# A change to a kernel

A Trainium2 kernel in raw Bass for eight cores. Each change is traced through the code before it is run; then its result is given, and at the end why.

## The inputs

From the reference program:

~~~python
D_MODEL = 1024
BATCH = 8
SEQ = 2048
DEPTH = 4
GRID_W = 64
CTX_LEN = 256
N_MIXERS = 3
Q_BLOCK = 128
ROPE_THETA = 10000.0
LN_EPS = 1e-5
RMS_EPS = 1e-6
NEG_INF = -1e30
A_HEADS = 8
A_KV_HEADS = 2
A_HEAD_DIM = 128
B_HEADS = 16
B_KV_HEADS = 4
B_HEAD_DIM = 64
WINDOW = 128
C_HEADS = 8
C_HEAD_DIM = 64
N_GROUPS = 4
EXPERTS_PER_GROUP = 8
EXPERT_FF = 512
TOP_K = 2
N_A = (DEPTH + 2) // 3
N_B = (DEPTH + 1) // 3
N_C = DEPTH // 3
DEEPNORM_ALPHA = (2.0 * DEPTH) ** 0.25
DEEPNORM_BETA = (8.0 * DEPTH) ** -0.25
kernel_name = 'hybrid_diffusion_backbone'
def setup_inputs(seed: int = 0) -> dict:
    key = jax.random.key(seed)
    ks = iter(jax.random.split(key, 32))
    D = D_MODEL
    def nrm(shape, scale):
        return jax.random.normal(next(ks), shape, jnp.float32) * scale
    a_qkv = (A_HEADS + 2 * A_KV_HEADS) * A_HEAD_DIM
    b_qkv = (B_HEADS + 2 * B_KV_HEADS) * B_HEAD_DIM
    c_qkv = 3 * 2 * C_HEADS * C_HEAD_DIM
    n_exp = N_GROUPS * EXPERTS_PER_GROUP
    return {
        'x': nrm((BATCH, SEQ, D), 1.0),
        'c': nrm((BATCH, D), 1.0),
        'ctx': nrm((BATCH, CTX_LEN, D), 1.0),
        'c_ctx': nrm((D,), 1.0),
        'w_mod': nrm((DEPTH, D, 6 * D), 0.5 * D ** -0.5),
        'b_mod': nrm((DEPTH, 6 * D), 0.02),
        'ln_gain': 1.0 + nrm((DEPTH, 2, D), 0.02),
        'ln_bias': nrm((DEPTH, 2, D), 0.02),
        'a_w_qkv': nrm((N_A, D, a_qkv), D ** -0.5),
        'a_q_gain': 1.0 + nrm((N_A, A_HEAD_DIM), 0.02),
        'a_k_gain': 1.0 + nrm((N_A, A_HEAD_DIM), 0.02),
        'a_w_o': nrm((N_A, A_HEADS * A_HEAD_DIM, D), DEEPNORM_BETA * (A_HEADS * A_HEAD_DIM) ** -0.5),
        'b_w_qkv': nrm((N_B, D, b_qkv), D ** -0.5),
        'b_sink': nrm((N_B, B_HEADS), 0.5),
        'b_w_o': nrm((N_B, B_HEADS * B_HEAD_DIM, D), DEEPNORM_BETA * (B_HEADS * B_HEAD_DIM) ** -0.5),
        'c_w_qkv': nrm((N_C, D, c_qkv), D ** -0.5),
        'c_lam_q1': nrm((N_C, C_HEAD_DIM), 0.1),
        'c_lam_k1': nrm((N_C, C_HEAD_DIM), 0.1),
        'c_lam_q2': nrm((N_C, C_HEAD_DIM), 0.1),
        'c_lam_k2': nrm((N_C, C_HEAD_DIM), 0.1),
        'c_subln_gain': 1.0 + nrm((N_C, 2 * C_HEAD_DIM), 0.02),
        'c_w_o': nrm((N_C, 2 * C_HEADS * C_HEAD_DIM, D), DEEPNORM_BETA * (2 * C_HEADS * C_HEAD_DIM) ** -0.5),
        'moe_w_group': nrm((DEPTH, D, N_GROUPS), D ** -0.5),
        'moe_b_group': nrm((DEPTH, N_GROUPS), 0.01),
        'moe_w_expert': nrm((DEPTH, D, n_exp), D ** -0.5),
        'moe_b_expert': nrm((DEPTH, n_exp), 0.01),
        'moe_w_gate': nrm((DEPTH, N_GROUPS, EXPERTS_PER_GROUP, D, EXPERT_FF), D ** -0.5),
        'moe_w_up': nrm((DEPTH, N_GROUPS, EXPERTS_PER_GROUP, D, EXPERT_FF), D ** -0.5),
        'moe_w_down': nrm((DEPTH, N_GROUPS, EXPERTS_PER_GROUP, EXPERT_FF, D), DEEPNORM_BETA * EXPERT_FF ** -0.5),
    }
~~~

## The kernel

This version passes the check below. Parts that the changes do not touch are left out, as marked.

~~~python
import contextlib
import itertools
import math
import numpy as np
import concourse.bass as bass
import concourse.mybir as mybir
from concourse.bass_utils import run_bass_kernel_spmd
F32 = mybir.dt.float32
BF16 = mybir.dt.bfloat16
I32 = mybir.dt.int32
AF = mybir.ActivationFunctionType
ALU = mybir.AluOpType
AX = mybir.AxisListType
D = 1024
SEQ = 2048
NCTX = 256
NT = SEQ + NCTX
NTILE = NT // 128
DEPTH = 4
ALPHA = (2.0 * DEPTH) ** 0.25
LN_EPS = 1e-5
RMS_EPS = 1e-6
THETA = 10000.0
ST = [(0, 512), (512, 512), (1024, 512), (1536, 512), (2048, 256)]
DMA_RING = 8
RING_OF = {"conv": 6}
def ring_len(name):
    return RING_OF.get(name, DMA_RING)
MAXB = 67
WSLOT = 12288
NSLOT = 6
DIRECT = (2, 5)
CONV_US = 10.0
class _Op:
    __slots__ = ("eng", "fn", "deps", "dma", "sig", "dsem", "dval", "idx", "bg", "ring", "reg")
    def __init__(self, eng, fn, deps, dma, idx, ring):
        self.ring = ring
        self.reg = None
        self.eng = eng
        self.fn = fn
        self.deps = deps
        self.dma = dma
        self.sig = 0
        self.dsem = None
        self.dval = 0
        self.idx = idx
        self.bg = False
class Prog:
    ENGS = ("pe", "act", "dve", "pool", "sp")
    def __init__(self, nc):
        self.nc = nc
        self.ops = []
        self.last_w = {}
        self.readers = {}
        self.dma_hist = {}
        self.last_on = {}
        self.bar = {}
        self.cur = None
    def add(self, eng, fn, r=(), w=(), dma=False, bg=False, ring=None):
        deps = set()
        for b in r:
            lw = self.last_w.get(b)
            if lw is not None:
                deps.add(lw)
        for b in w:
            lw = self.last_w.get(b)
            if lw is not None:
                deps.add(lw)
            for x in self.readers.get(b, ()):
# ... lines 70 to 73 left out
        ring = ring or eng
        op = _Op(eng, fn, deps, dma, idx, ring)
        op.bg = bg
# ... lines 77 to 92 left out
    def barrier(self):
        s = set(self.last_on.values())
        for h in self.dma_hist.values():
            s |= {d for d in h[-DMA_RING:] if not self.ops[d].bg}
        for e in self.ENGS:
            self.bar[e] = set(s) | self.bar.get(e, set())
    def pe(self, fn, r=(), w=()):
        return self.add("pe", fn, r, w)
    def act(self, fn, r=(), w=()):
        return self.add("act", fn, r, w)
    def dve(self, fn, r=(), w=()):
        return self.add("dve", fn, r, w)
    def pool(self, fn, r=(), w=()):
        return self.add("pool", fn, r, w)
    def dma(self, eng, fn, r=(), w=(), bg=False, ring=None):
        return self.add(eng, fn, r, w, dma=True, bg=bg, ring=ring)
    def emit(self):
# ... lines 110 to 140 left out
        with contextlib.ExitStack() as es:
            csem = {e: es.enter_context(nc.semaphore("s_" + e)) for e in self.ENGS}
            dsem = {}
            for e in dcount:
                for k in range(min(ring_len(e), dcount[e])):
                    dsem[(e, k)] = es.enter_context(nc.semaphore("d_%s_%d" % (e, k)))
            block = es.enter_context(nc.Block())
            by_eng = {e: [op for op in ops if op.eng == e] for e in self.ENGS}
            def run(engname, eng):
                waited = {}
                held = {}
                def waits(deps, known):
                    for d in sorted(deps):
                        dop = ops[d]
                        if dop.dma:
                            sem, val, key = dsem[dop.dsem], dop.dval, ("d",) + dop.dsem
                        else:
                            sem, val, key = csem[dop.eng], dop.sig, ("c", dop.eng)
                        if known.get(key, 0) >= val:
                            continue
                        known[key] = val
                        eng.wait_ge(sem, val)
                def one(op, known):
                    waits([d for d in op.deps if ops[d].dma or op.dma or not (ops[d].eng == "pe" and engname == "pe")], known)
                    ins = op.fn(eng)
                    if op.dma:
                        ins.then_inc(dsem[op.dsem], 16)
                    elif op.sig:
                        ins.then_inc(csem[engname], 1)
# ... lines 170 to 213 left out
            def _(eng):
                run("pe", eng)
            @block.scalar
            def _(eng):
                run("act", eng)
            @block.vector
            def _(eng):
                run("dve", eng)
            @block.gpsimd
            def _(eng):
                run("pool", eng)
            @block.sync
            def _(eng):
                run("sp", eng)
def _consts():
    ident = np.eye(128, dtype=np.float32)
    def rmat(hd):
        nf = hd // 4
        R = np.zeros((128, 128), np.float32)
        for b in range(0, 128, hd):
            for ax in range(2):
                o = b + ax * 2 * nf
                for f in range(nf):
                    R[o + f, o + nf + f] = -1.0
                    R[o + nf + f, o + f] = 1.0
        return np.ascontiguousarray(R.T)
    def tab(hd):
        nf = hd // 4
        t = np.arange(SEQ)
# ... lines 243 to 261 left out
    aux = np.zeros((128, 384), np.float32)
# ... lines 263 to 273 left out
INPUT_SHAPES = {
# ... lines 275 to 285 left out
def build_nc(n_layers=DEPTH):
    nc = bass.Bass("TRN2", target_bir_lowering=False)
    I = {k: nc.dram_tensor(k, v, F32, kind="ExternalInput").ap() for k, v in INPUT_SHAPES.items()}
    out = nc.dram_tensor("out", [SEQ, D], F32, kind="ExternalOutput").ap()
    xs = nc.dram_tensor("xs_scr", [NT, D], F32, kind="Internal").ap()
    md = nc.dram_tensor("md_scr", [4, 2, 6 * D], F32, kind="Internal").ap()
    hd_ = nc.dram_tensor("h_scr", [NT, D], BF16, kind="Internal").ap()
    ys = nc.dram_tensor("y_scr", [MAXB * 128, D], F32, kind="Internal").ap()
    wc = [nc.dram_tensor("wc_scr%d" % k, [32, 128, WSLOT], BF16, kind="Internal").ap() for k in range(n_layers)]
    base = [16512]
    def alloc(name, shape, dt, off=None):
        nbytes = int(np.prod(shape[1:])) * (2 if dt == BF16 else 4)
        if off is None:
            off = base[0]
            base[0] += (nbytes + 63) // 64 * 64
        return nc.alloc_sbuf_tensor_at(name, shape, dt, offset=off)
# ... lines 302 to 315 left out
    aux = alloc("aux", [128, 384], F32)
# ... lines 317 to 320 left out
    btab = alloc("btab", [1, 68, 4], I32)
# ... lines 322 to 325 left out
    KB = 1024
# ... lines 327 to 337 left out
    WBASE = W0
# ... lines 339 to 349 left out
    xT = [alloc("xT%d" % i, [128, 8, 128], BF16, M0 + 8 * KB + 2 * KB * i) for i in range(2)]
    sil = [alloc("sil%d" % i, [128, 512], F32, M0 + 12 * KB + 2 * KB * i) for i in range(2)]
    hid = [alloc("hid%d" % i, [128, 4, 128], BF16, M0 + 16 * KB + KB * i) for i in range(2)]
    hidT = [alloc("hidT%d" % i, [128, 4, 128], BF16, M0 + 18 * KB + KB * i) for i in range(2)]
# ... lines 354 to 365 left out
    S = [alloc("S%d" % i, [128, 512], F32, M0 + 18 * KB + 2 * KB * i) for i in range(4)]
# ... lines 367 to 376 left out
    psall = nc.alloc_psum_tensor("psall", [128, 4096], F32)
    ps = [psall[:, i * 512:(i + 1) * 512] for i in range(8)]
    PS = ["ps%d" % i for i in range(8)]
    P = Prog(nc)
# ... lines 381 to 392 left out
        def __init__(self, chunks, bufs):
            self.q, self.bufs, self.loaded, self.done, self.late = list(chunks), bufs, 0, 0, []
            self.fill()
        def fill(self):
            while self.loaded < len(self.q) and self.loaded < self.done + len(self.bufs):
                i, j = self.q[self.loaded]
                b = self.bufs[self.loaded % len(self.bufs)]
                z = mcnt[0] % 8
                mcnt[0] += 1
                mz[(i, j)] = z
                P.dma("sp", lambda e, i=i, j=j, z=z: e.dma_start(out=bm[z][:], in_=I["b_mod"][i:i + 1, j * 512:(j + 1) * 512].broadcast_to([2, 512])), w=["bm%d" % z])
                P.dma("sp", lambda e, i=i, j=j, b=b: e.dma_start(
                    out=wm[b][:], in_=I["w_mod"][i][:, j * 512:(j + 1) * 512].rearrange("(c p) n -> p c n", p=128)), w=["wm%d" % b])
                self.loaded += 1
# ... lines 407 to 420 left out
        def add(self):
            for i, j, z, pb, pn in self.late:
                P.dve(lambda e, z=z, pb=pb: e.tensor_tensor(out=m_sb[z % 4][:], in0=pb[0:2, :], in1=bm[z][:], op=ALU.add), r=[pn, "bm%d" % z], w=["m_sb%d" % (z % 4)])
                P.dma("sp", lambda e, i=i, j=j, z=z: e.dma_start(out=md[i][:, j * 512:(j + 1) * 512], in_=m_sb[z % 4][:]), r=["m_sb%d" % (z % 4)], w=["md%d_%d" % (i, j)])
            self.late = []
    mcnt, mz = [0], {}
    def mdn(i, v):
        return ["md%d_%d" % (i, 2 * v), "md%d_%d" % (i, 2 * v + 1)]
# ... lines 429 to 433 left out
    def bcast_row(dst_ap, src_row, name, r=()):
        P.dma("sp", lambda e: e.dma_start(out=dst_ap, in_=src_row.rearrange("(o n) -> o n", o=1).broadcast_to([128, src_row.shape[0]])), r=r, w=[name])
    def load_mod(i):
        for slot, (v, row) in enumerate([(0, 0), (1, 0), (0, 1), (1, 1)]):
            P.dma("sp", lambda e, slot=slot, v=v, row=row: e.dma_start(
                out=modT[:, slot, :], in_=md[i][row, v * D:(v + 1) * D].rearrange("(c p) -> p c", p=128)),
                r=mdn(i, v), w=["modT%d" % slot])
        for slot in (1, 3):
            P.dve(lambda e, slot=slot: e.tensor_scalar(out=modT[:, slot, :], in0=modT[:, slot, :], scalar1=1.0,
                                                       scalar2=None, op0=ALU.add), r=["modT%d" % slot], w=["modT%d" % slot])
    def load_gate(i, v):
        for row in range(2):
            bcast_row(gb[:, row, :], md[i][row, v * D:(v + 1) * D], "gb%d" % row, r=mdn(i, v))
    def load_ln(i, j):
        bcast_row(lnp[:, 0, :], I["ln_gain"][i, j, :], "lnp0")
        bcast_row(lnp[:, 1, :], I["ln_bias"][i, j, :], "lnp1")
    def ln_stats(t, src, nm_src):
        o, z = 32 * (t % 2), "_%d" % (t % 2)
        st6 = rscr[:, o:o + 12].rearrange("p (a b) -> p a b", a=2)
        for h in range(2):
            P.dve(lambda e, h=h: e.bn_stats(out=st6[:, h, :], in_=src[:, h * 512:(h + 1) * 512]), r=[nm_src], w=["st6" + z])
        P.dve(lambda e: e.bn_aggr(out=rscr[:, o + 12:o + 14], in_=rscr[:, o:o + 12]), r=["st6" + z], w=["mv" + z])
        P.act(lambda e: e.activation(out=rscr[:, o + 14:o + 15], in_=rscr[:, o + 13:o + 14], func=AF.Ln, bias=small[:, 0:1], scale=1.0),
              r=["mv" + z, "small"], w=["sd" + z])
        P.act(lambda e: e.activation(out=rscr[:, o + 15:o + 16], in_=rscr[:, o + 14:o + 15], func=AF.Exp, scale=-0.5), r=["sd" + z], w=["rstd" + z])
    def ln_apply(t, src, dst, nm_src, nm_dst):
        o, z = 32 * (t % 2), "_%d" % (t % 2)
        P.dve(lambda e: e.scalar_tensor_tensor(out=dst, in0=src, scalar=rscr[:, o + 12:o + 13], in1=lnp[:, 0, :],
                                               op0=ALU.subtract, op1=ALU.mult), r=[nm_src, "mv" + z, "lnp0"], w=[nm_dst])
        P.dve(lambda e: e.scalar_tensor_tensor(out=dst, in0=dst, scalar=rscr[:, o + 15:o + 16], in1=lnp[:, 1, :],
                                               op0=ALU.mult, op1=ALU.add), r=[nm_dst, "rstd" + z, "lnp1"], w=[nm_dst])
    def build_hT_tile(src, nm_src, t, sc_slot, sh_slot, pb2, n_act):
# ... lines 466 to 470 left out
        for c in range(8):
# ... lines 472 to 474 left out
            if c < n_act:
                P.act(lambda e, pin=pin, dst=dst, c=c: e.activation(out=dst, in_=pin, func=AF.Identity,
                                                                    scale=modT[:, sc_slot, c:c + 1],
                                                                    bias=modT[:, sh_slot, c:c + 1]),
                      r=[PS[pb2 + c // 4], "modT%d" % sc_slot, "modT%d" % sh_slot], w=["hT_%d_%d" % (t, c // 4)])
            else:
                P.dve(lambda e, pin=pin, dst=dst, c=c: e.tensor_scalar(out=dst, in0=pin, scalar1=modT[:, sc_slot, c:c + 1],
                                                                       scalar2=modT[:, sh_slot, c:c + 1], op0=ALU.mult,
                                                                       op1=ALU.add),
                      r=[PS[pb2 + c // 4], "modT%d" % sc_slot, "modT%d" % sh_slot], w=["hT_%d_%d" % (t, c // 4)])
    def hT_names(t0, n):
        return ["hT_%d_%d" % (t, z) for t in range(t0 // 128, (t0 + n) // 128) for z in range(2)]
    def wsrc_of(i):
        return [I["moe_w_gate"][i].rearrange("g e (p c) n -> (g e) p (c n)", c=8),
                I["moe_w_up"][i].rearrange("g e (p c) n -> (g e) p (c n)", c=8),
                I["moe_w_down"][i].rearrange("g e (p c) n -> (g e) p (c n)", c=4)]
    KCOLS = {0: 1536, 1: 1536, 2: 3072}
    wq_s = [None] + [nc.dram_tensor("wq_scr%d" % k, [128, 8 * KCOLS[k % 3]], BF16, kind="Internal").ap() for k in range(1, n_layers)]
    wo_s = [None] + [nc.dram_tensor("wo_scr%d" % k, [128, 8 * D], BF16, kind="Internal").ap() for k in range(1, n_layers)]
    cvq = []
    for i_ in range(n_layers):
        if i_:
            wi = [I["a_w_qkv"], I["b_w_qkv"], I["c_w_qkv"]][i_ % 3][i_ // 3].rearrange("(c p) n -> p c n", p=128)
            wo_i = [I["a_w_o"], I["b_w_o"], I["c_w_o"]][i_ % 3][i_ // 3].rearrange("(c p) n -> p c n", p=128)
            nk = KCOLS[i_ % 3]
            for c in range(0, 8, 2):
                cvq.append((i_ - 1, wq_s[i_][:, c * nk:(c + 2) * nk].rearrange("p (c n) -> p c n", c=2), wi[:, c:c + 2, :], "wqs%d" % i_))
            for c in range(0, 8, 4):
                cvq.append((i_ - 1, wo_s[i_][:, c * D:(c + 4) * D].rearrange("p (c n) -> p c n", c=4), wo_i[:, c:c + 4, :], "wos%d" % i_))
        for ex in range(NSLOT, 32):
            for q in range(0 if ex % NSLOT in DIRECT else 3):
                cvq.append((i_, wc[i_][ex][:, q * 4096:(q + 1) * 4096], wsrc_of(i_)[q][ex], "wc_%d_%d" % (i_, ex)))
    cvt = [0.0]
    def conv_one():
        _, dst, src, nm = cvq.pop(0)
        P.dma("pool", lambda e: e.dma_start(out=dst, in_=src), w=[nm + "_%d" % len(cvq)], bg=True, ring="conv")
        cvn.setdefault(nm, []).append(nm + "_%d" % len(cvq))
    cvn = {}
    def conv_time(i, us):
        cvt[0] += us
        while cvt[0] >= CONV_US:
            cvt[0] -= CONV_US
            conv_some(i, 1)
    def conv_some(i, k):
        for _ in range(k):
            if cvq and cvq[0][0] <= i + 1:
                conv_one()
    def conv_upto(i, ex):
        while cvq and cvq[0][0] <= i and (cvq[0][3][1] != "c" or int(cvq[0][3].split("_")[2]) <= ex):
            conv_one()
    nblk = [0]
    def gather_tile(t):
        k = t % 4
        for q in range(2):
            P.dma("pool", lambda e, q=q: e.indirect_dma_start(
                out=yg[:, k, q, :], out_offset=None, in_=ys,
                in_offset=bass.IndirectOffsetOnAxis(ap=dest[:, q, t:t + 1], axis=0)),
                r=["dest"] + ["ys_%d" % b for b in range(nblk[0])], w=["yg%d_%d" % (k, q)])
    def load_x1(t):
        P.dma("sp", lambda e: e.dma_start(out=cx[t % 5][:], in_=xs[t * 128:(t + 1) * 128, :]), r=["xs_%d" % t], w=["cx%d" % (t % 5)])
# ... lines 535 to 555 left out
    def layer(i):
# ... lines 557 to 559 left out
        n_tok_tiles = NTILE if need_ctx else 16
# ... lines 561 to 575 left out
        def x_load(t):
            if i == 0:
                src_d = I["x"][t * 128:(t + 1) * 128, :] if t < 16 else I["ctx"][(t - 16) * 128:(t - 15) * 128, :]
            else:
                src_d = xs[t * 128:(t + 1) * 128, :]
            P.dma("sp", lambda e: e.dma_start(out=xt[t % 4][:], in_=src_d), r=["xs_%d" % t], w=["xt%d" % (t % 4)])
        def p1a_a(t):
            if i == 0:
                for u in ([0, 1, 2] if t == 0 else [t + 2]):
                    if u < NTILE:
                        x_load(u)
            else:
                combine_tile(t)
                ln_stats(t, cx[t % 5][:], "cx%d" % (t % 5))
        def p1a_n(t):
            s = t % 4
            if i > 0:
                ln_apply(t, cx[t % 5][:], xt[s][:], "cx%d" % (t % 5), "xt%d" % s)
                P.dma("sp", lambda e, s=s, t=t: e.dma_start(out=xs[t * 128:(t + 1) * 128, :], in_=xt[s][:]),
                      r=["xt%d" % s], w=["xs_%d" % t])
        def p1a_b(t):
            s = t % 4
            lat = t < 16
            build_hT_tile(xt[s][:], "xt%d" % s, t, 1 if lat else 3, 0 if lat else 2, 2 * (t % 2), 4 if i == 0 else 8)
# ... lines 600 to 652 left out
        def nS():
            sidx[0] = (sidx[0] + 1) % 4
            return S[sidx[0]], "S%d" % sidx[0]
        def nB():
            bidx[0] = (bidx[0] + 1) % 6
            return Bs[bidx[0]], "B%d" % bidx[0]
        wcnt = [0]
        def load_wchunk(cols_list):
            s = wcnt[0] % 4
            wcnt[0] += 1
            for (d0, s0, n) in cols_list:
                P.dma("sp" if i else "pool", lambda e, s=s, d0=d0, s0=s0, n=n: e.dma_start(
                    out=wring[s][:, :, d0:d0 + n], in_=wqkv[:, :, s0:s0 + n]), r=cvn.get("wqs%d" % i, []),
                    w=["wring%d%s" % (s, "b" if d0 else "")])
            return wring[s], "wring%d" % s
# ... lines 668 to 730 left out
        def names_fm(nm, c, t0, n):
            res = []
            for (a, b) in ST:
                if a < t0 + n and t0 < a + b:
                    res.append("%s_%d_%d" % (nm, c, a))
            return res
        def plan(g):
            if kind == 0:
                ch = [([(0, (4 * g + j) * 128, 128)], qT, 4 * g + j, "qT", "A_q") for j in range(4)]
                ch.append(([(0, 1024 + g * 128, 128)], kT, 0, "kT", "A_k"))
            elif kind == 1:
                ch = [([(0, (4 * g + j) * 128, 128)], qT, 4 * g + j, "qT", "rope") for j in range(4)]
                ch += [([(0, 1024 + (2 * g + j) * 64, 64), (64, 1024 + (2 * g + j) * 64, 64)], kT, j, "kT", "rope") for j in range(2)]
            else:
                ch = [([(0, (4 * g + j) * 128, 128)], qT, 4 * g + j, "qT", "rope") for j in range(4)]
                ch += [([(0, 1024 + (4 * g + j) * 128, 128)], kT, j, "kT", "rope") for j in range(4)]
            return ch
        vcols, vsrc0, vstep = ((128, 1280, 128), (128, 1280, 128), (512, 2048, 512))[kind]
        def load_wv(g):
            vsrc = vsrc0 + g * vstep
            P.dma("sp" if i else "pool", lambda e: e.dma_start(
                out=wv[:, :, 0:vcols], in_=wqkv[:, :, vsrc:vsrc + vcols]), r=cvn.get("wqs%d" % i, []), w=["wv"])
        ahead = [load_wchunk(c[0]) for c in plan(0)[0:3]]
        for g in range(2):
# ... lines 755 to 784 left out
            def attend(groups, qk_fn, pv_fn, z_on, n, obanks, zbank, out_fn, us):
                conv_time(i, us)
                G = len(groups)
# ... lines 788 to 836 left out
                def z_fin():
                    if kind == 0 and G > 1:
                        P.dve(lambda e: e.tensor_tensor(out=za[:, 0, 0:n], in0=za[:, 0, 0:n], in1=za[:, 1, 0:n], op=ALU.add), r=[zan], w=[zan])
                        P.pe(lambda e: e.matmul(ps[zbank][:, 0:n], lhsT=ones_f[:], rhs=za[:, 0, 0:n], start=False, stop=True),
                             r=[zan, "ones_f"], w=[PS[zbank]])
# ... lines 842 to 858 left out
            def run_pend():
                run_late()
                for zf, fn in pend:
                    zf()
                    x = fn()
                    if x is not None:
                        late.append(x)
                pend.clear()
            def run_late():
                for x in late:
                    x()
                late.clear()
# ... lines 871 to 884 left out
                        def out_fn(h=h, t0=t0, n=n, ob=ob, zb=zb, qn=qn):
                            def fin():
                                rz, rzn = nS()
                                P.act(lambda e: e.activation(out=rz[:, 0:n], in_=ps[zb][:, 0:n], func=AF.Ln), r=[PS[zb]], w=[rzn])
                                P.act(lambda e: e.activation(out=rz[:, 0:n], in_=rz[:, 0:n], func=AF.Exp, scale=-1.0), r=[rzn], w=[rzn])
                                return lambda: P.dve(lambda e: e.tensor_tensor(out=qT[:, h, t0:t0 + n], in0=ps[ob][:, 0:n], in1=rz[:, 0:n], op=ALU.mult),
                                                     r=[PS[ob], rzn], w=[qn])
                            return fin
# ... lines 893 to 912 left out
                        def out_fn(qc=qc, t0=t0, n=n, obs=obs, qn=qn):
                            for m in range(2):
                                h = 2 * qc + m
                                ph = 64 * m
                                zs, zsn = nS()
                                P.act(lambda e, m=m, h=h, zs=zs: e.activation(out=zs[64:128, 0:n], in_=ps[obs[m]][64:128, 0:n], func=AF.Ln,
                                                                              bias=esb[64:128, h:h + 1], scale=1.0), r=[PS[obs[m]], "esb"], w=[zsn])
                                P.act(lambda e, zs=zs: e.activation(out=zs[64:128, 0:n], in_=zs[64:128, 0:n], func=AF.Exp, scale=-1.0), r=[zsn], w=[zsn])
                                P.dve(lambda e, m=m, ph=ph, zs=zs: e.tensor_tensor(out=qT[ph:ph + 64, qc, t0:t0 + n], in0=ps[obs[m]][0:64, 0:n],
                                                                                   in1=zs[64:128, 0:n], op=ALU.mult), r=[PS[obs[m]], zsn], w=[qn])
# ... lines 923 to 944 left out
                            def fin():
                                P.act(lambda e: e.activation(out=S0[:, 0:n], in_=ps[zb][:, 0:n], func=AF.Ln), r=[PS[zb] + "_0", PS[zb] + "_1"], w=["S0"])
                                P.act(lambda e: e.activation(out=S0[:, 0:n], in_=S0[:, 0:n], func=AF.Exp, scale=-1.0), r=["S0"], w=["S0"])
                                for u in range(2):
                                    P.dve(lambda e, u=u: e.tensor_copy(out=S1[64 * u:64 * u + 64, 0:n], in_=S0[64 - 64 * u:128 - 64 * u, 0:n]), r=["S0"], w=["S1"])
                                for u, (ra, rb) in enumerate(((S0, S1), (S1, S0))):
                                    P.dve(lambda e, u=u, ra=ra: e.tensor_tensor(out=S2[64 * u:64 * u + 64, 0:n], in0=S2[64 * u:64 * u + 64, 0:n],
                                                                                in1=ra[64 * u:64 * u + 64, 0:n], op=ALU.mult), r=["S2", "S0", "S1"], w=["S2"])
                                    P.pool(lambda e, u=u, rb=rb: e.tensor_tensor(out=S3_[64 * u:64 * u + 64, 0:n], in0=S3_[64 * u:64 * u + 64, 0:n],
                                                                                 in1=rb[64 * u:64 * u + 64, 0:n], op=ALU.mult), r=["S3", "S0", "S1"], w=["S3"])
                                P.dve(lambda e: e.tensor_tensor(out=qT[:, h, t0:t0 + n], in0=S2[:, 0:n], in1=S3_[:, 0:n], op=ALU.add),
                                      r=["S2", "S3"], w=[qn])
# ... lines 957 to 1011 left out
        def p3_ln(t):
            nm = "xr%d" % (t % 4)
            ln_apply(t, xr[t % 4][:], xr[t % 4][:], nm, nm)
            P.dma("sp", lambda e: e.dma_start(out=xs[t * 128:(t + 1) * 128, :], in_=xr[t % 4][:]), r=[nm], w=["xs_%d" % t])
        def load_hrow(row):
            for q, v in ((0, 4), (1, 3)):
                P.dma("sp", lambda e, q=q, v=v: e.dma_start(
                    out=hrow[:, q, :], in_=md[i][row, v * D:(v + 1) * D].rearrange("(o n) -> o n", o=1).broadcast_to([128, D])),
                    r=mdn(i, v), w=["hrow%d" % q])
        def load_static(ex):
            [P.dma("pool", lambda e, q=q: e.dma_start(out=wbuf[:, ex * WSLOT + q * 4096:ex * WSLOT + (q + 1) * 4096], in_=wsrc_of(i)[q][ex]),
                   w=["Ws%d_%d" % (ex, q)], bg=True, ring="wldp") for q in range(3)]
        load_hrow(0)
        for ex in range(2):
            load_static(ex)
        def p3_h(t):
            k = t % 2
            if t == 16:
                load_hrow(1)
            P.dve(lambda e: e.scalar_tensor_tensor(out=hF[k][:], in0=hrow[:, 0, :], scalar=1.0, in1=xr[t % 4][:], op0=ALU.add, op1=ALU.mult),
                  r=["hrow0", "xr%d" % (t % 4)], w=["hF%d" % k])
            P.dve(lambda e: e.tensor_tensor(out=hF[k][:], in0=hF[k][:], in1=hrow[:, 1, :], op=ALU.add),
                  r=["hrow1", "hF%d" % k], w=["hF%d" % k])
            P.act(lambda e: e.activation(out=hB[t % 4][:], in_=hF[k][:].rearrange("p (k c) -> p c k", c=8), func=AF.Identity),
                  r=["hF%d" % k], w=["hB%d" % (t % 4)])
            P.dma("sp", lambda e: e.dma_start(out=hd_[t * 128:(t + 1) * 128, :], in_=hB[t % 4][:].rearrange("p c k -> p (c k)")),
                  r=["hB%d" % (t % 4)], w=["hd_%d" % t])
        def p3_r(t):
            k = t % 2
            pb2 = 2 + 2 * k
            for c in range(8):
                pb = ps[pb2 + c // 4]
                P.pe(lambda e, c=c, pb=pb: e.transpose(out=pb[:, (c % 4) * 128:(c % 4 + 1) * 128],
                                                       in_=hF[k][:, c * 128:(c + 1) * 128], identity=identF[:]),
                     r=["hF%d" % k, "identF"], w=[PS[pb2 + c // 4]])
            hTf = hTfs[k]
            for z in range(2):
                P.act(lambda e, z=z: e.activation(out=hTf[:, 4 * z:4 * z + 4, :], in_=ps[pb2 + z][:].rearrange("p (c n) -> p c n", c=4), func=AF.Identity),
                      r=[PS[pb2 + z]], w=["hTf%d_%d" % (k, z)])
        def p3_g(t):
            k = t % 2
            hTf = hTfs[k]
            pr, prn = ps[6 + k], PS[6 + k]
            for c in range(8):
                P.pe(lambda e, c=c, pr=pr: e.matmul(pr[:, 0:36], lhsT=hTf[:, c, :], rhs=wr[:, c, :], start=(c == 0), stop=(c == 7)),
                     r=["hTf%d_%d" % (k, c // 4), "wr0", "wr1"], w=[prn])
            P.dve(lambda e: e.tensor_tensor(out=Lall[:, t, :], in0=pr[:, 0:36], in1=brb[:], op=ALU.add), r=[prn, "brb0", "brb1"], w=["Lall"])
        for t in range(n_tok_tiles + 3):
            if 2 <= t < n_tok_tiles + 2:
                p3_h(t - 2)
            if 1 <= t < n_tok_tiles + 1:
                p3_ln(t - 1)
            if t < n_tok_tiles:
                p3_a(t)
                ln_stats(t, xr[t % 4][:], "xr%d" % (t % 4))
            if 2 <= t < n_tok_tiles + 2:
                p3_r(t - 2)
            if t >= 3:
                p3_g(t - 3)
        P.barrier()
        NB = MAXB if need_ctx else 63
        nblk[0] = NB
        comb_tiles[0] = n_tok_tiles
        load_static(2)
        load_static(3)
        load_static(4)
        load_gate(i, 5)
        load_ln(i, 1)
        route(n_tok_tiles, NB)
        load_static(5)
        moe(NB, i)
        P.barrier()
    btw = [None]
    def route(T, NB):
        A = [x[:, 0:T, :] for x in rA]
        B = [x[:, 0:T] for x in rB]
        R = ["rt"]
        def dv(fn, r=(), w=()):
            P.dve(fn, r=R + list(r), w=R + list(w))
        def tt(out, a, b, op, r=(), w=()):
            dv(lambda e: e.tensor_tensor(out=out, in0=a, in1=b, op=op), r, w)
        def red(out, a, op):
            dv(lambda e: e.tensor_reduce(out=out, in_=a, axis=AX.X, op=op))
        def b3(x, n):
            return x.unsqueeze(2).broadcast_to([128, T, n])
        def row3(x, n):
            return x.unsqueeze(1).broadcast_to([128, T, n])
        G = Lall[:, 0:T, 0:4]
        g1, g2, g3 = rG[:, 0, 0:T, :], rG[:, 1, 0:T, :], rG[:, 2, 0:T, :]
        gmax, gsum, cm, m1, m2, dl_ = B[0], B[1], B[2], B[3], B[4], B[5]
        red(gmax, G, ALU.max)
        tt(g1, G, b3(gmax, 4), ALU.subtract, w=["ge"])
        tt(g2, G, b3(gmax, 4), ALU.is_equal)
        tt(g2, g2, row3(aux[:, 296:300], 4), ALU.mult, r=["aux"])
        red(cm, g2, ALU.max)
        tt(g2, g2, b3(cm, 4), ALU.is_equal)
        dv(lambda e: e.tensor_scalar(out=g2, in0=g2, scalar1=-1.0, scalar2=1e30, op0=ALU.add, op1=ALU.mult))
        P.act(lambda e: e.activation(out=g3, in_=g1, func=AF.Exp), r=["ge"], w=["gx"])
        Em, one1, one2, cand = A[0], A[1], A[2], A[3]
        E4 = Lall[:, 0:T, 4:36].rearrange("p t (g x) -> p t g x", g=4)
        dv(lambda e: e.tensor_tensor(out=Em.rearrange("p t (g x) -> p t g x", g=4), in0=E4,
                                     in1=g2.unsqueeze(3).broadcast_to([128, T, 4, 8]), op=ALU.add))
        rev = row3(aux[:, 264:296], 32)
        for one, mx in ((one1, m1), (one2, m2)):
            red(mx, Em, ALU.max)
            tt(cand, Em, b3(mx, 32), ALU.is_equal)
            tt(cand, cand, rev, ALU.mult)
            red(cm, cand, ALU.max)
            tt(one, cand, b3(cm, 32), ALU.is_equal)
            if one is one1:
                dv(lambda e: e.scalar_tensor_tensor(out=Em, in0=one1, scalar=-3e30, in1=Em, op0=ALU.mult, op1=ALU.add))
        tt(dl_, m2, m1, ALU.subtract, w=["dl_"])
# ... lines 1124 to 1139 left out
        ne, nb_, cend, bb, one_, e0, e1, e2 = [x[:] for x in rE]
# ... lines 1141 to 1150 left out
        tt(Pre, Pre, Rk, ALU.add, r=["Rk"])
# ... lines 1152 to 1162 left out
        for q in range(2):
            tk = slice(q * NTILE, q * NTILE + T)
            dv(lambda e, q=q, tk=tk: e.tensor_tensor(out=ohq[:, tk, :], in0=row3(aux[:, 0:MAXB], MAXB), in1=b3(qf[:, q, :], MAXB), op=ALU.is_equal), r=["aux"])
            dv(lambda e, q=q, tk=tk: e.tensor_scalar(out=ohx[:, tk, 0, :], in0=ohq[:, tk, :], scalar1=aux[:, 256:257], scalar2=None, op0=ALU.mult), r=["aux"])
            dv(lambda e, q=q, tk=tk: e.tensor_tensor(out=ohx[:, tk, 1, :], in0=ohq[:, tk, :], in1=b3(aux[:, 300:300 + T], MAXB), op=ALU.mult), r=["aux"])
            dv(lambda e, q=q, tk=tk: e.tensor_tensor(out=ohr[:, tk, :], in0=row3(aux[:, 0:128], 128), in1=b3(rf[:, q, :], 128), op=ALU.is_equal),
               r=["aux"], w=["oh%d" % q])
        n_ = 0
        for q in range(2):
            for t in range(T):
                P.pe(lambda e, q=q, t=t, n_=n_: e.matmul(ps[4][:, 0:2 * MAXB], lhsT=ohr[:, q * NTILE + t, :],
                                                         rhs=ohx[:, q * NTILE + t, :, :].rearrange("p a b -> p (a b)"),
                                                         start=(n_ == 0), stop=(n_ == 2 * T - 1)),
                     r=["oh%d" % q], w=[PS[4]])
                n_ += 1
        tab = rC[1][:].rearrange("p a b -> p (a b)")
        for k, col in ((0, 256), (1, 257)):
            dv(lambda e, k=k, col=col: e.tensor_scalar(out=e0, in0=cend, scalar1=aux[:, col:col + 1], scalar2=None, op0=ALU.is_le), r=["aux"])
            red(tab[:, k:k + 1], e0, ALU.add)
        dv(lambda e: e.tensor_scalar(out=tab[:, 0:2], in0=tab[:, 0:2], scalar1=31.0, scalar2=None, op0=ALU.min))
        tt(tab[:, 4:5], tab[:, 0:1], tab[:, 1:2], ALU.is_gt)
        dv(lambda e: e.tensor_scalar(out=tab[:, 5:6], in0=tab[:, 0:1], scalar1=float(NSLOT), scalar2=None, op0=ALU.is_ge))
        tt(tab[:, 1:2], tab[:, 4:5], tab[:, 5:6], ALU.mult)
        dv(lambda e: e.tensor_scalar(out=tab[:, 8:18], in0=aux[:, 340:350], scalar1=tab[:, 0:1], scalar2=None, op0=ALU.is_le), r=["aux"])
        red(tab[:, 6:7], tab[:, 8:18], ALU.add)
        dv(lambda e: e.scalar_tensor_tensor(out=tab[:, 2:3], in0=tab[:, 6:7], scalar=-float(NSLOT), in1=tab[:, 0:1], op0=ALU.mult, op1=ALU.add))
        dv(lambda e: e.tensor_scalar(out=tab[:, 2:3], in0=tab[:, 2:3], scalar1=float(WSLOT), scalar2=None, op0=ALU.mult), w=["tab"])
        for k in range(2):
            dv(lambda e, k=k: e.tensor_scalar(out=tab[:, 20 + k:21 + k], in0=tab[:, 2:3], scalar1=float(DIRECT[k] * WSLOT), scalar2=None, op0=ALU.is_equal))
        tt(tab[:, 20:21], tab[:, 20:21], tab[:, 21:22], ALU.add)
        tt(tab[:, 20:21], tab[:, 20:21], tab[:, 1:2], ALU.mult)
        tt(tab[:, 1:2], tab[:, 1:2], tab[:, 20:21], ALU.subtract, w=["tab"])
        dv(lambda e: e.tensor_scalar(out=tab[:, 22:23], in0=aux[:, 256:257], scalar1=0.0, scalar2=None, op0=ALU.is_equal), r=["aux"])
        tt(tab[:, 22:23], tab[:, 22:23], cend[:, 31:32], ALU.mult)
        tt(tab[:, 3:4], tab[:, 22:23], tab[:, 20:21], ALU.add, w=["tab"])
        for k in range(4):
            P.pe(lambda e, k=k: e.matmul(ps[5][0:1, k * 128:(k + 1) * 128], lhsT=tab[:, k:k + 1], rhs=identF[:], start=True, stop=True),
                 r=["tab", "identF"], w=[PS[5]])
        btw[0] = P.act(lambda e: e.activation(out=btab[0:1, :, 0:4].rearrange("o b k -> o k b"), in_=ps[5][0:1, 0:512].rearrange("o (k b) -> o k b", k=4)[:, :, 0:68],
                                     func=AF.Identity), r=[PS[5]], w=["btab"])
        dv(lambda e: e.tensor_copy(out=rC[0][:].rearrange("p a b -> p (a b)")[:, 0:MAXB], in_=ps[4][:, 0:MAXB]), r=[PS[4]])
        dv(lambda e: e.scalar_tensor_tensor(out=lst[:], in0=ps[4][:, MAXB:2 * MAXB], scalar=128.0,
                                            in1=rC[0][:].rearrange("p a b -> p (a b)")[:, 0:MAXB], op0=ALU.mult, op1=ALU.add), r=[PS[4]], w=["lst"])
        P.dve(lambda e: e.tensor_reduce(out=gsum, in_=g3, axis=AX.X, op=ALU.add), r=["gx"] + R, w=R)
        dv(lambda e: e.reciprocal(out=gsum, in_=gsum))
        dv(lambda e: e.tensor_scalar(out=B[7], in0=B[6], scalar1=1.0, scalar2=None, op0=ALU.add), r=["dx"])
        dv(lambda e: e.reciprocal(out=B[7], in_=B[7]))
        tt(wts[:, 0, 0:T], B[7], gsum, ALU.mult, w=["wts"])
        tt(wts[:, 1, 0:T], wts[:, 0, 0:T], B[6], ALU.mult, r=["wts", "dx"], w=["wts"])
        P.barrier()
    def moe(NB, li):
        preg = {}
        i_of = [li]
        def free_vals(e, vals):
            vc = e.get_value_cache()
            for x in vals:
                h = vc.lookup(x)
                if h is not None:
                    e.free_register(h.val)
        def drop(e, v, k):
            a = v + k if k else v
            free_vals(e, ([a] if k else []) + [a * 2, a * 2 + WBASE])
        def dmm(e, out_ap, lhsT, v, k, start, stop):
            ins = e.matmul(out_ap, lhsT=lhsT, rhs=wbuf[:, bass.ds(v + k, 512)], start=start, stop=stop)
            drop(e, v, k)
            return ins
        def gath(j):
            k = j % 4
            P.dma("pool", lambda e: e.indirect_dma_start(out=xg[k][:], out_offset=None, in_=hd_,
                                                         in_offset=bass.IndirectOffsetOnAxis(ap=lst[:, j:j + 1], axis=0)),
                  r=["lst"] + ["hd_%d" % t for t in range(comb_tiles[0])], w=["xg%d_%d" % (li, k)], bg=True, ring="gx%d" % li)
        def wload(j):
            def go(e):
                if "r" not in preg:
                    preg["r"] = [e.alloc_register("wl%d_%d" % (z, li)) for z in range(3)]
                e.reg_load(preg["r"], btab[0:1, j, 0:3])
                ve, vf, vs = (e.snap(preg["r"][0], min_val=0, max_val=31), e.snap(preg["r"][1], min_val=0, max_val=1),
                              e.snap(preg["r"][2], min_val=0, max_val=(NSLOT - 1) * WSLOT))
                src = wc[li][bass.ds(ve, 1)].rearrange("o p n -> (o p) n")
                ins = e.dma_start(out=wbuf[:, bass.ds(vs, WSLOT)], in_=src, cond=vf)
                drop(e, vs, 0)
                x = src.offset
                free_vals(e, [x, x * vf, x * vf + vf, x * vf + vf + -1, (x * vf + vf + -1) * 2, ve, vf, vs])
                return ins
            P.dma("sp", go, r=["btab"] + [z for ex in range(NSLOT, min(32, j + 1)) if ex % NSLOT not in DIRECT for z in cvn["wc_%d_%d" % (li, ex)]], w=["Wt%d" % j, "Bk%d" % (j - NSLOT)], bg=True, ring="wld")
        def wdirect(j):
            def go(q):
                def f(e):
                    if q == 0:
                        if "d" not in preg:
                            preg["d"] = [e.alloc_register("wd%d_%d" % (z, li)) for z in range(3)]
                        for z, col in enumerate((0, 3, 2)):
                            e.reg_load(preg["d"][z], btab[0:1, j, col:col + 1])
                        preg["dv"] = (e.snap(preg["d"][0], min_val=0, max_val=31), e.snap(preg["d"][1], min_val=0, max_val=1),
                                      e.snap(preg["d"][2], min_val=0, max_val=(NSLOT - 1) * WSLOT))
                    ve, vf, vs = preg["dv"]
                    src = wsrc_of(li)[q][bass.ds(ve, 1)].rearrange("o p n -> (o p) n")
                    ins = e.dma_start(out=wbuf[:, bass.ds(vs + q * 4096, 4096)], in_=src, cond=vf)
                    drop(e, vs, q * 4096)
                    if q == 2:
                        x = src.offset
                        lo = ve * (D * 512)
                        free_vals(e, [lo] + ([x] if i_of[0] else []) + [x * vf, x * vf + vf, x * vf + vf + -1, (x * vf + vf + -1) * 4, ve, vf, vs])
                    return ins
                return f
            for q in range(3):
                P.dma("pool", go(q), r=["btab"], w=["Wd%d_%d" % (j, q)] + (["Bp%d" % (j - NSLOT)] if q == 0 else []), bg=True, ring="wldp")
        def stA(j):
            k, x = j % 4, j % 2
            for c in range(8):
                P.pe(lambda e, c=c: e.transpose(out=ps[6].bitcast(BF16)[:, c * 128:(c + 1) * 128], in_=xg[k][:, c * 128:(c + 1) * 128], identity=identB[:]),
                     r=["xg%d_%d" % (li, k), "identB"], w=[PS[6]])
            src = ps[6].bitcast(BF16)
            if P.cur is None:
                P.act(lambda e: e.activation(out=xT[x][:].rearrange("p c n -> p (c n)"), in_=src, func=AF.Identity), r=[PS[6]], w=["xT%d" % x])
            else:
                P.dve(lambda e: e.tensor_copy(out=xT[x][:].rearrange("p c n -> p (c n)"), in_=src), r=[PS[6]], w=["xT%d" % x])
        def stB(j):
            x = j % 2
            deps = ["Ws%d_%d" % (ex, q) for ex in range(min(j + 1, NSLOT)) for q in range(3)] + (["Wt%d" % j] + ["Wd%d_%d" % (j, q) for q in range(3)] if j >= NSLOT else [])
            for q in range(2):
                pb, pn = ps[2 * q + x], PS[2 * q + x]
                for c in range(8):
                    def f(e, q=q, c=c, pb=pb):
                        if q == 0 and c == 0:
                            if "p" not in preg:
                                preg["p"] = [e.alloc_register("ws%d_%d" % (z, li)) for z in range(3)]
                                preg["pv"] = {}
                            r = preg["p"][j % 3]
                            if j % 3 in preg["pv"]:
                                e.free_register(preg["pv"][j % 3].val)
                            e.reg_load(r, btab[0:1, j, 2:3])
                            preg["pv"][j % 3] = e.snap(r, min_val=0, max_val=(NSLOT - 1) * WSLOT)
                        v = preg["pv"][j % 3]
                        return dmm(e, pb[:], xT[x][:, c, :], v, q * 4096 + c * 512, c == 0, c == 7)
                    P.pe(f, r=["xT%d" % x, "btab", "Bk%d" % j, "Bp%d" % j] + deps, w=[pn])
            P.act(lambda e: e.activation(out=sil[x][:], in_=ps[x][:], func=AF.Silu), r=[PS[x]], w=["sil%d" % x])
            P.dve(lambda e: e.tensor_tensor(out=hid[x][:], in0=sil[x][:].rearrange("p (k c) -> p c k", c=4),
                                            in1=ps[2 + x][:].rearrange("p (k c) -> p c k", c=4), op=ALU.mult),
                  r=["sil%d" % x, PS[2 + x]], w=["hid%d" % x])
        def stC(j):
            x = j % 2
            pt = ps[7].bitcast(BF16)
            for c in range(4):
                P.pe(lambda e, c=c: e.transpose(out=pt[:, c * 128:(c + 1) * 128], in_=hid[x][:, c, :], identity=identB[:]),
                     r=["hid%d" % x, "identB"], w=[PS[7]])
            P.dve(lambda e: e.tensor_copy(out=hidT[x][:].rearrange("p c n -> p (c n)"), in_=pt[:, 0:512]), r=[PS[7]], w=["hidT%d" % x])
        def stD(j):
            x = j % 2
            for half in range(2):
                pb, pn = ps[4 + half], PS[4 + half]
                for c in range(4):
                    def f(e, c=c, pb=pb, half=half):
                        v = preg["pv"][j % 3]
                        return dmm(e, pb[:], hidT[x][:, c, :], v, 8192 + c * 1024 + half * 512, c == 0, c == 3)
                    P.pe(f, r=["hidT%d" % x, "Bk%d" % j, "Bp%d" % j], w=[pn])
            if P.cur is None:
                P.act(lambda e: e.activation(out=yo[x][:, 0:512], in_=ps[4][:], func=AF.Identity), r=[PS[4]], w=["yo%d_0" % x])
            else:
                P.dve(lambda e: e.tensor_copy(out=yo[x][:, 0:512], in_=ps[4][:]), r=[PS[4]], w=["yo%d_0" % x])
            P.dve(lambda e: e.tensor_copy(out=yo[x][:, 512:1024], in_=ps[5][:]), r=[PS[5]], w=["yo%d_1" % x])
            P.dma("sp", lambda e: e.dma_start(out=ys[j * 128:(j + 1) * 128, :], in_=yo[x][:]), r=["yo%d_0" % x, "yo%d_1" % x], w=["ys_%d" % j])
        minb = 2 * comb_tiles[0]
        def at(blk, fn):
            P.cur = (str(li), blk, btab[0:1, 0, 3:4], btw[0]) if blk >= minb else None
            fn(blk)
        for j in range(4):
            at(j, gath)
        at(0, stA)
        for j in range(NB + 1):
            if j >= 1:
                at(j - 1, stC)
            if j + 1 < NB:
                at(j + 1, stA)
            if j < NB:
                at(j, stB)
            if j >= 1:
                at(j - 1, stD)
            if 1 <= j <= 30:
                conv_upto(li, j - 1 + NSLOT)
                if cvq and cvq[0][0] <= li:
                    conv_one()
            if 1 <= j and j - 1 + NSLOT < NB:
                at(j - 1 + NSLOT, wload)
            if j + 4 < NB:
                at(j + 4, gath)
            P.cur = None
            if 1 <= j and j - 1 + NSLOT < NB:
                wdirect(j - 1 + NSLOT)
        P.cur = None
    for i_ in range(n_layers):
        layer(i_)
    for t in range(17):
        if t < 16:
            combine_tile(t)
            ln_stats(t, cx[t % 5][:], "cx%d" % (t % 5))
        if t >= 1:
            u, s = t - 1, (t - 1) % 4
# ... lines 1361 to 1365 left out
_CONSTS = None
def kernel(**inputs):
    global _CONSTS
    if _CONSTS is None:
        _CONSTS = _consts()
# ... lines 1371 to 1387 left out
~~~

## The check

Each version is built for the chip and then run in the instruction-level simulator with its race detector on. The run must end, and the outputs must be finite and agree with the reference within bounds. A version can fail by a data race, a semaphore race, a deadlock, NaN or inf, wrong values, a read of memory that it has not written, or a refusal by the build. The simulator fills memory that was never written with NaN and refuses most reads of bytes that still belong to an earlier tile.

## Change 1, to the kernel above

~~~diff
--- before.py
+++ after.py
@@ -23,13 +23,13 @@
 THETA = 10000.0
 ST = [(0, 512), (512, 512), (1024, 512), (1536, 512), (2048, 256)]
 DMA_RING = 8
-RING_OF = {"conv": 6}
+RING_OF = {"conv": 6, "gx0w": 12, "gx1w": 12}
 def ring_len(name):
     return RING_OF.get(name, DMA_RING)
 MAXB = 67
 WSLOT = 12288
 NSLOT = 6
-DIRECT = (2, 5)
+DIRECT = ((2, 5), (2, 5), (), ())
 CONV_US = 10.0
 class _Op:
     __slots__ = ("eng", "fn", "deps", "dma", "sig", "dsem", "dval", "idx", "bg", "ring", "reg")
@@ -502,7 +502,7 @@
             for c in range(0, 8, 4):
                 cvq.append((i_ - 1, wo_s[i_][:, c * D:(c + 4) * D].rearrange("p (c n) -> p c n", c=4), wo_i[:, c:c + 4, :], "wos%d" % i_))
         for ex in range(NSLOT, 32):
-            for q in range(0 if ex % NSLOT in DIRECT else 3):
+            for q in range(0 if ex % NSLOT in DIRECT[i_] else 3):
                 cvq.append((i_, wc[i_][ex][:, q * 4096:(q + 1) * 4096], wsrc_of(i_)[q][ex], "wc_%d_%d" % (i_, ex)))
     cvt = [0.0]
     def conv_one():
@@ -1077,12 +1077,12 @@
         load_static(4)
         load_gate(i, 5)
         load_ln(i, 1)
-        route(n_tok_tiles, NB)
+        route(n_tok_tiles, NB, i)
         load_static(5)
         moe(NB, i)
         P.barrier()
     btw = [None]
-    def route(T, NB):
+    def route(T, NB, li):
         A = [x[:, 0:T, :] for x in rA]
         B = [x[:, 0:T] for x in rB]
         R = ["rt"]
@@ -1187,14 +1187,17 @@
         red(tab[:, 6:7], tab[:, 8:18], ALU.add)
         dv(lambda e: e.scalar_tensor_tensor(out=tab[:, 2:3], in0=tab[:, 6:7], scalar=-float(NSLOT), in1=tab[:, 0:1], op0=ALU.mult, op1=ALU.add))
         dv(lambda e: e.tensor_scalar(out=tab[:, 2:3], in0=tab[:, 2:3], scalar1=float(WSLOT), scalar2=None, op0=ALU.mult), w=["tab"])
-        for k in range(2):
-            dv(lambda e, k=k: e.tensor_scalar(out=tab[:, 20 + k:21 + k], in0=tab[:, 2:3], scalar1=float(DIRECT[k] * WSLOT), scalar2=None, op0=ALU.is_equal))
-        tt(tab[:, 20:21], tab[:, 20:21], tab[:, 21:22], ALU.add)
-        tt(tab[:, 20:21], tab[:, 20:21], tab[:, 1:2], ALU.mult)
-        tt(tab[:, 1:2], tab[:, 1:2], tab[:, 20:21], ALU.subtract, w=["tab"])
-        dv(lambda e: e.tensor_scalar(out=tab[:, 22:23], in0=aux[:, 256:257], scalar1=0.0, scalar2=None, op0=ALU.is_equal), r=["aux"])
-        tt(tab[:, 22:23], tab[:, 22:23], cend[:, 31:32], ALU.mult)
-        tt(tab[:, 3:4], tab[:, 22:23], tab[:, 20:21], ALU.add, w=["tab"])
+        for k in range(2 if DIRECT[li] else 0):
+            dv(lambda e, k=k: e.tensor_scalar(out=tab[:, 20 + k:21 + k], in0=tab[:, 2:3], scalar1=float(DIRECT[li][k] * WSLOT), scalar2=None, op0=ALU.is_equal))
+        if DIRECT[li]:
+            tt(tab[:, 20:21], tab[:, 20:21], tab[:, 21:22], ALU.add)
+            tt(tab[:, 20:21], tab[:, 20:21], tab[:, 1:2], ALU.mult)
+            tt(tab[:, 1:2], tab[:, 1:2], tab[:, 20:21], ALU.subtract, w=["tab"])
+            dv(lambda e: e.tensor_scalar(out=tab[:, 22:23], in0=aux[:, 256:257], scalar1=0.0, scalar2=None, op0=ALU.is_equal), r=["aux"])
+            tt(tab[:, 22:23], tab[:, 22:23], cend[:, 31:32], ALU.mult)
+            tt(tab[:, 3:4], tab[:, 22:23], tab[:, 20:21], ALU.add, w=["tab"])
+        else:
+            dv(lambda e: e.tensor_copy(out=tab[:, 3:4], in_=cend[:, 31:32]), w=["tab"])
         for k in range(4):
             P.pe(lambda e, k=k: e.matmul(ps[5][0:1, k * 128:(k + 1) * 128], lhsT=tab[:, k:k + 1], rhs=identF[:], start=True, stop=True),
                  r=["tab", "identF"], w=[PS[5]])
@@ -1244,7 +1247,7 @@
                 x = src.offset
                 free_vals(e, [x, x * vf, x * vf + vf, x * vf + vf + -1, (x * vf + vf + -1) * 2, ve, vf, vs])
                 return ins
-            P.dma("sp", go, r=["btab"] + [z for ex in range(NSLOT, min(32, j + 1)) if ex % NSLOT not in DIRECT for z in cvn["wc_%d_%d" % (li, ex)]], w=["Wt%d" % j, "Bk%d" % (j - NSLOT)], bg=True, ring="wld")
+            P.dma("sp", go, r=["btab"] + [z for ex in range(NSLOT, min(32, j + 1)) if ex % NSLOT not in DIRECT[li] for z in cvn["wc_%d_%d" % (li, ex)]], w=["Wt%d" % j, "Bk%d" % (j - NSLOT)], bg=True, ring="wld")
         def wdirect(j):
             def go(q):
                 def f(e):
@@ -1266,7 +1269,7 @@
                     return ins
                 return f
             for q in range(3):
-                P.dma("pool", go(q), r=["btab"], w=["Wd%d_%d" % (j, q)] + (["Bp%d" % (j - NSLOT)] if q == 0 else []), bg=True, ring="wldp")
+                P.dma("pool", go(q), r=["btab"], w=["Wd%d_%d_%d" % (li, j, q)] + (["Bp%d_%d" % (li, j - NSLOT)] if q == 0 else []), bg=True, ring="gx%dw" % li)
         def stA(j):
             k, x = j % 4, j % 2
             for c in range(8):
@@ -1279,7 +1282,7 @@
                 P.dve(lambda e: e.tensor_copy(out=xT[x][:].rearrange("p c n -> p (c n)"), in_=src), r=[PS[6]], w=["xT%d" % x])
         def stB(j):
             x = j % 2
-            deps = ["Ws%d_%d" % (ex, q) for ex in range(min(j + 1, NSLOT)) for q in range(3)] + (["Wt%d" % j] + ["Wd%d_%d" % (j, q) for q in range(3)] if j >= NSLOT else [])
+            deps = ["Ws%d_%d" % (ex, q) for ex in range(min(j + 1, NSLOT)) for q in range(3)] + (["Wt%d" % j] + ["Wd%d_%d_%d" % (li, j, q) for q in range(3 if DIRECT[li] else 0)] if j >= NSLOT else [])
             for q in range(2):
                 pb, pn = ps[2 * q + x], PS[2 * q + x]
                 for c in range(8):
@@ -1295,7 +1298,7 @@
                             preg["pv"][j % 3] = e.snap(r, min_val=0, max_val=(NSLOT - 1) * WSLOT)
                         v = preg["pv"][j % 3]
                         return dmm(e, pb[:], xT[x][:, c, :], v, q * 4096 + c * 512, c == 0, c == 7)
-                    P.pe(f, r=["xT%d" % x, "btab", "Bk%d" % j, "Bp%d" % j] + deps, w=[pn])
+                    P.pe(f, r=["xT%d" % x, "btab", "Bk%d" % j, "Bp%d_%d" % (li, j)] + deps, w=[pn])
             P.act(lambda e: e.activation(out=sil[x][:], in_=ps[x][:], func=AF.Silu), r=[PS[x]], w=["sil%d" % x])
             P.dve(lambda e: e.tensor_tensor(out=hid[x][:], in0=sil[x][:].rearrange("p (k c) -> p c k", c=4),
                                             in1=ps[2 + x][:].rearrange("p (k c) -> p c k", c=4), op=ALU.mult),
@@ -1315,7 +1318,7 @@
                     def f(e, c=c, pb=pb, half=half):
                         v = preg["pv"][j % 3]
                         return dmm(e, pb[:], hidT[x][:, c, :], v, 8192 + c * 1024 + half * 512, c == 0, c == 3)
-                    P.pe(f, r=["hidT%d" % x, "Bk%d" % j, "Bp%d" % j], w=[pn])
+                    P.pe(f, r=["hidT%d" % x, "Bk%d" % j, "Bp%d_%d" % (li, j)], w=[pn])
             if P.cur is None:
                 P.act(lambda e: e.activation(out=yo[x][:, 0:512], in_=ps[4][:], func=AF.Identity), r=[PS[4]], w=["yo%d_0" % x])
             else:
@@ -1346,9 +1349,8 @@
                 at(j - 1 + NSLOT, wload)
             if j + 4 < NB:
                 at(j + 4, gath)
-            P.cur = None
-            if 1 <= j and j - 1 + NSLOT < NB:
-                wdirect(j - 1 + NSLOT)
+            if DIRECT[li] and 1 <= j and j - 1 + NSLOT < NB:
+                at(j - 1 + NSLOT, wdirect)
         P.cur = None
     for i_ in range(n_layers):
         layer(i_)
~~~

### Trace

1. The hunks in order.
 - `RING_OF` gains `"gx0w": 12, "gx1w": 12`. `DIRECT` becomes one tuple per layer: `(2, 5)` for layers 0 and 1, empty for 2 and 3.
 - `cvq` building uses `DIRECT[i_]`, so layers 2 and 3 convert all experts 6..31 into `wc_scr2` and `wc_scr3`.
 - `route` gets `li`. The direct-flag arithmetic on `tab` columns 1, 3, 20..22 is kept for layers 0 and 1. Layers 2 and 3 get a copy of `cend[:, 31:32]` into `tab[:, 3:4]`.
 - `wload` reads filter by `DIRECT[li]`.
 - `wdirect` gets names `Wd{li}_{j}_{q}` and `Bp{li}_{j-6}`, and ring `gx{li}w`.
 - `stB` and `stD` read the new names.
 - The `moe` loop calls `wdirect` only if `DIRECT[li]`, now through `at(...)`, so it is skippable for blocks at or past `minb`.

2. Conversions for layers 2 and 3. Question: does every `cvn["wc_2_ex"]` key exist when `wload` looks it up? The loop calls `conv_upto(li, j - 1 + NSLOT)` for j = 1..30, before `at(j - 1 + NSLOT, wload)`.
 - j=1: converts through ex 6, and `wload(6)` reads ex 6 only.
 - j=10: converts through 15, and `wload(15)` reads 6..15.
 - j=26: converts through 31. From there `min(32, j + 1)` caps the list at 31.
 Each name is three conversions, q 0..2, into columns q*4096..(q+1)*4096, which is 12288 = `WSLOT`. The load takes a full row of `wc[li]`, so no unwritten column is read. In layers 0 and 1 the missing keys 8, 11, ..., 29 are filtered by `not in DIRECT[li]`. No key error and no unwritten DRAM read.

3. Next layer's projections. `wqs3` and `wos3` are queued with label 2, behind all of layer 2's experts. With ex bound 31 reached at j=26, `cvq[0][3][1] != "c"` lets the q and o items through until `wc_3_6`, label 3, stops the loop. They are converted before layer 3. The longer queue (78 instead of 54 per late layer) does not leave them behind.

4. Table columns, layers 2 and 3. Column 1 keeps `tab[:, 4:5] * tab[:, 5:6]`: the expert changed and is at least 6. Nothing is subtracted, so `wload` loads slots 2 and 5 too, as step 2's data requires. Column 2 is the slot offset, unchanged. Column 3 is used only as `btab[0:1, 0, 3:4]`, the block count. The old value is `(aux[:,256:257]==0)*cend31 + direct flag`. Block 0's flag is 0, since expert 0 is below `NSLOT`. If column 256 is 0 on partition 0 (its fill in `_consts` is left out; the block comparison uses it as the block index), the old value there is `cend31`. The new copy gives that same value on partition 0. Other partitions hold it too, but only `wdirect` reads column 3 there, and it is not called.

5. Ordering of that copy. `dv` adds `rt` to reads and writes, so it is chained after the column 1 and 2 writes on VectorE. The trunk matmuls read `tab`, whose last writer is now the copy, so their wait covers all four columns. Columns 20..22 go unwritten in layers 2 and 3, and nothing reads them. Source and destination are both `[128,1]` views already used as VectorE operands. Closed.

6. `wdirect` under `at`. `minb = 2*comb_tiles[0]` = 36 for 18 token tiles. For j=1 it loads block 6 with `P.cur` None. At j=30 it is block 35, still unconditional. At j=31 it is block 36, the first conditional one. The last is block 66 at j=61. The pool order there is gath(35), wdirect(36), gath(36), wdirect(37), ..., gath(65), wdirect(66), gath(66). The block numbers never fall, and `conv_one` runs only for j up to 30, so no unconditional pool op sits between conditional ones. How `emit` and `run` lower a skipped group is left out.

7. Is a skipped load needed? Block 50 is skipped only if 50 is at or past the block count. Its consumers, `stB(50)` and `stD(50)`, run under the same block number and are skipped too. Before the change such a load had its condition bit to say no. No live block loses weights.

8. Does anything outside the skipped range wait on `gx0w`? The readers of `Wd0_50_q` are only the `stB(50)` matmuls. `Bp0_44` is read by `stB(44)` and `stD(44)`, and written by `wdirect(50)`. Both names carry `li`, so layer 1's block 6 cannot inherit a dependency on a skipped layer-0 DMA. With the old shared `Wd%d_%d` it would have. The ring is per layer too, so layer 1's `load_static` on `wldp` no longer meets a skippable DMA. `barrier` drops `bg` DMAs, and the last pool op is still gath(66). No wait is left on an increment that might not come, whether or not the left-out code compensates `gx` rings.

9. Ring reuse inside a layer. Three DMAs per block in 12 slots put block 40's q=0 on the semaphore of block 36's q=0. If 40 is live, 36 is live. The history rule is in left-out lines of `add`. `dsem` creation uses `ring_len(e)`, which returns 12, and `barrier`'s slice of 8 touches only non-bg entries. Semaphores: about 5 engine ones, 6 for conv, 8 each for sp, pool, wld, wldp and gx0..gx3, plus 24 new, near 99. The Trainium skill's overview gives 256 on the core, of which some are reserved; the count fits.

10. Slot reuse across layers. Question: can layer 0's last direct load still be landing when layer 1's `load_static` writes `wbuf`, now that they share no ring? Each issued `wdirect(j)` is waited on by `stB(j)`, live under the same test, and the end-of-`moe` `P.barrier()` waits for PE. The DMA page asks for the full completion count, and `dop.dval` grows by 16 per use. Landed before the barrier; closed.

11. Overwrite inside a layer. `wdirect(41)` writes `Bp0_35`, so it waits for the `stB(35)` and `stD(35)` matmuls. It is issued at j=36 after `stD(35)`, so PE does not need block 41 to get there. No cycle. `wload` keeps its own `Bk` wait, and the column 1 and 3 flags are exclusive in layers 0 and 1.

12. Registers. `preg["d"]` is allocated at q=0 of block 6, outside any condition. `preg["dv"]` is snapped at q=0 and used at q=1 and 2 of the same block, all with the same block number. `wload` already snaps and frees inside a condition, and PE's `preg["pv"]` is carried between ops. The value cache's handling across a branch is unseen, so this is the remaining doubt together with the `gx` lowering.

13. Weighing. Layers 2 and 3 agree among `cvq`, table flags, `wload` and `stB`. Reads of `Bp2_j` have no writer and add no wait, but `Bk` still guards the slot. The riskiest new access is the skippable direct load into `wbuf`, closed by `Wd%d_%d_%d` read in `stB` under the same block test and by per-layer ring and names. The printed lines forecast a pass, with doubt left in the unseen branch emission.

Verdict before the run: it passes the check (chance of passing: 80 in 100).

### Result

The version passed the check.

## Why change 1 passed

A near version deadlocked:

~~~text
DeadlockException: Deadlock detected!
simulate(): machine quiescent with 5 timeline(s) still parked — deadlock:
  The program has branches, so an instruction said to be still to come may never run.
  Core 0: PE is stuck at I-29898 (EventSemaphore): d_gx0w_0 (Sem151) is 176 and must be >= 192. PL I-112620 (DMACopy, kernel.py:1263) would have added 16, but PL has gone past it and it hasn't run.
  Core 0: DVE is stuck at I-97574 (EventSemaphore, just before kernel.py:1303): s_pe (Sem100) is 9813 and must be >= 9829. PE I-29912 (Matmult, kernel.py:1229) would add 1, but comes 11 instructions after I-29898, where PE is stuck; 13559 more instructions would add to it.
[cut]
~~~

From that version to this one:

~~~diff
--- before.py
+++ after.py
@@ -1270,5 +1270,5 @@
                 return f
             for q in range(3):
-                P.dma("pool", go(q), r=["btab"], w=["Wd%d_%d" % (j, q)] + (["Bp%d" % (j - NSLOT)] if q == 0 else []), bg=True, ring="gx%dw" % li)
+                P.dma("pool", go(q), r=["btab"], w=["Wd%d_%d_%d" % (li, j, q)] + (["Bp%d_%d" % (li, j - NSLOT)] if q == 0 else []), bg=True, ring="gx%dw" % li)
         def stA(j):
             k, x = j % 4, j % 2
@@ -1283,5 +1283,5 @@
         def stB(j):
             x = j % 2
-            deps = ["Ws%d_%d" % (ex, q) for ex in range(min(j + 1, NSLOT)) for q in range(3)] + (["Wt%d" % j] + ["Wd%d_%d" % (j, q) for q in range(3 if DIRECT[li] else 0)] if j >= NSLOT else [])
+            deps = ["Ws%d_%d" % (ex, q) for ex in range(min(j + 1, NSLOT)) for q in range(3)] + (["Wt%d" % j] + ["Wd%d_%d_%d" % (li, j, q) for q in range(3 if DIRECT[li] else 0)] if j >= NSLOT else [])
             for q in range(2):
                 pb, pn = ps[2 * q + x], PS[2 * q + x]
@@ -1299,5 +1299,5 @@
                         v = preg["pv"][j % 3]
                         return dmm(e, pb[:], xT[x][:, c, :], v, q * 4096 + c * 512, c == 0, c == 7)
-                    P.pe(f, r=["xT%d" % x, "btab", "Bk%d" % j, "Bp%d" % j] + deps, w=[pn])
+                    P.pe(f, r=["xT%d" % x, "btab", "Bk%d" % j, "Bp%d_%d" % (li, j)] + deps, w=[pn])
             P.act(lambda e: e.activation(out=sil[x][:], in_=ps[x][:], func=AF.Silu), r=[PS[x]], w=["sil%d" % x])
             P.dve(lambda e: e.tensor_tensor(out=hid[x][:], in0=sil[x][:].rearrange("p (k c) -> p c k", c=4),
@@ -1319,5 +1319,5 @@
                         v = preg["pv"][j % 3]
                         return dmm(e, pb[:], hidT[x][:, c, :], v, 8192 + c * 1024 + half * 512, c == 0, c == 3)
-                    P.pe(f, r=["hidT%d" % x, "Bk%d" % j, "Bp%d" % j], w=[pn])
+                    P.pe(f, r=["hidT%d" % x, "Bk%d" % j, "Bp%d_%d" % (li, j)], w=[pn])
             if P.cur is None:
                 P.act(lambda e: e.activation(out=yo[x][:, 0:512], in_=ps[4][:], func=AF.Identity), r=[PS[4]], w=["yo%d_0" % x])
~~~

The easiest place to break was a live block of layer 1 inheriting a dependency on a layer 0 direct load that was skipped at run time. `"Bp%d_%d" % (li, j - NSLOT)`, read as `"Bp%d_%d" % (li, j)`, and `"Wd%d_%d_%d" % (li, j, q)` together prevent it.

In layer 1, `stB(44)` comes before layer 1's own `wdirect(50)`. With the shared name `Bp44`, its last writer is therefore layer 0's `wdirect(50)`.

The message fits. Ring `gx0w` has 12 slots and takes three DMAs per block, so slot 0 carries q=0 of blocks 6, 10, ..., 46, 50. That makes 11 increments of 16 = 176 up to block 46, and block 50 would bring 192. Pool "has gone past it and it hasn't run". PE, likely at layer 1's `stB(44)`, waits for ever. DVE is 16 matmuls short (9813 against 9829), which is one `stB`: two q times eight c.

In the starting kernel `wdirect` ran with `P.cur = None`, so every such DMA was issued and the shared name was harmless. The rule comes from the message and the code: no instruction that runs may wait for an increment from a branch that can be skipped, unless the instruction is live only when that branch is live too, or the skipped path makes that increment up. `wload` and the `ys` stores are skippable too, and their names `Bk%d` and `ys_%d` carry no `li`, yet both kernels pass. The left-out lines therefore presumably make up their rings, and the message shows that `gx0w` was not made up.

On a chip. No chip run of this version is shown, and a pass in the simulator leaves that open.

The trace in hindsight. The forecast was right. Step 8 decided it: names and ring carry `li`, and no live reader outside the skipped group waits for a skipped `gx0w` increment.

Its example is false: "layer 1's block 6 cannot inherit ... With the old shared `Wd%d_%d` it would have". Block 6 is below `minb` = 36, so layer 0's load of it is never skipped, and layer 1's `wdirect(6)` rewrites `Wd6_q` before `stB(6)` reads it. The name that likely carried the PE stall is `Bp44`.

Step 4's zero flag for block 0 assumes that the block's expert is below 6. Steps 6, 9 and 12 lean on left-out lines of `add`, `emit` and `run`. The pass settles the register and branch doubt of step 12 for the simulator only.

To carry over. When an unconditional DMA moves into a skippable block, list every later reader and writer of each dependency name it writes, including readers in the next layer that come before the name is rewritten, and every later DMA on its ring. Check that none can run and wait while the DMA was skipped.
